# Two transformer blocks, one with mixture of experts, one with gated feed-forward

A Trainium2 kernel in raw Bass, and a series of changes to it. Each change is traced through the code, then its result is given.

The kernel runs two transformer blocks over 256 tokens of width 1024, the first ending in a mixture of 32 experts and the second in a gated feed-forward with a three-tap convolution. A schedule lists the steps, and each engine walks it in its own instruction stream, with counting semaphores as the only order between engines. In `moe()` a loop of `passes * QUADS` trips handles four experts at a time: the tensor engine gathers tokens into banks 0 and 1, runs the up matmuls into bank 2, uses bank 3 for transposes, runs the down matmuls into banks 0 and 1, and scatters into banks 4 to 7. The scalar and vector engines evacuate those banks, and all three engines report through semaphores, six of which the tensor engine raises by one ahead of the loop. The feed-forward alternates two pairs of banks in the same manner, with `ff_conv` raised by one at its start.

## The inputs

The reference program's inputs, by name, type and shape:

~~~text
x: float32 [1, 256, 1024]
positions: int32 [1, 256]
norm1_g: float32 [1, 1024]
w_in: float32 [1, 1024, 7752]
sgu_norm_g: float32 [1, 1024]
sgu_w: float32 [1, 8, 128, 128]
sgu_b: float32 [1, 8, 128]
w_branch_a: float32 [1, 1024, 1024]
w_branch_b: float32 [1, 1024, 1024]
w_out: float32 [1, 1024, 1024]
norm2_g: float32 [1, 1024]
w_router_group: float32 [1, 1024, 4]
b_router_group: float32 [1, 4]
w_router_expert: float32 [1, 1024, 32]
b_router_expert: float32 [1, 32]
w_expert_in: float32 [1, 32, 1024, 512]
w_expert_out: float32 [1, 32, 256, 1024]
norm_f_g: float32 [1024]
ln1_2: float32 [1, 1024]
w_in_2: float32 [1, 1024, 5380]
b_f_2: float32 [1, 4]
sinks_2: float32 [1, 8]
w_pa_2: float32 [1, 256, 1024]
w_pb_2: float32 [1, 256, 1024]
w_pc_2: float32 [1, 512, 1024]
w_o_2: float32 [1, 1024, 1024]
ln2_2: float32 [1, 1024]
w_up_2: float32 [1, 1024, 5632]
conv_w_2: float32 [1, 3, 5632]
conv_b_2: float32 [1, 5632]
w_down_2: float32 [1, 2816, 1024]
rel_bias_2: float32 [32, 12]
ln_f_2: float32 [1024]
~~~

## The kernel

This version passes the check below. Parts that the changes do not touch are left out, as marked.

~~~python
import numpy as np
import concourse.bass as bass
from concourse import mybir
from contextlib import ExitStack
P = 128
S = 256
NT = S // P
D = 1024
KT = D // P
HEADS = 8
IDX_HEADS = 8
IDX_DIM = 64
SELECT = 64
GROUPS = 4
PER_GROUP = 8
EXPERTS = 32
FE = 256
BANK = 512
UNIT = 512
SLOTS = 6
QUAD = 4
CAP = P // QUAD
QUADS = EXPERTS // QUAD
HEADS_A, HEADS_B, HEADS_C = 4, 4, 8
HD2 = 64
FFN_TILES = 22
FFN_UNITS = FFN_TILES // 2
WINDOW = 128
NEG = -1e30
EPS = 1e-6
SCALE1 = 128 ** -0.5
SCALE2 = HD2 ** -0.5
SKEW = P + S
# ... lines 34 to 61 left out
def schedule():
    units, steps = [], []
    def unit(name, i, fills, dmas=1):
        units.append({"name": name, "i": i, "dmas": dmas})
        n = len(units) - 1
        out = []
        for k, f in enumerate(fills):
            out.append({"op": "pj", "kind": name, "i": f, "unit": n, "first": k == 0})
        return out
    def at(kind, i=0):
        steps.append({"op": "at", "kind": kind, "i": i})
# ... lines 73 to 136 left out
    for h in range(heads + 1):
# ... lines 138 to 143 left out
        if h >= 1:
            at("av", HEADS + h - 1)
    assert not gates
    steps.extend(unit("pab", 0, [], 2))
    pc = unit("pc", 0, [0, 1, 2, 3, 4, 5, 6, 7, 8, 9, 10, 11], 2)
# ... lines 149 to 162 left out
    for n, u in enumerate(units):
        u["slot"] = n % SLOTS
        in_slot[u["slot"]] = in_slot.get(u["slot"], 0) + 16 * u["dmas"]
        u["loaded"] = in_slot[u["slot"]]
        u["read"] = max([s["n"] + 1 for s in steps if s["op"] == "pj" and (s["unit"] == n or s.get("also") == n)])
    return units, units_one, steps, counts, where
def two_blocks(nc, a, out):
    fp32, i32 = mybir.dt.float32, mybir.dt.int32
    ALU = mybir.AluOpType
    ACT = mybir.ActivationFunctionType
    X = mybir.AxisListType.X
    units, units_one, steps, counts, where = schedule()
    ctx = ExitStack()
    with ctx:
        def sb(name, shape, dt=fp32):
            return ctx.enter_context(nc.sbuf_tensor(name, shape, dt))
        def sem(name):
            return ctx.enter_context(nc.semaphore(name))
# ... lines 181 to 229 left out
        def cell(n):
            used[0] += n
            return small[:, used[0] - n:used[0]]
# ... lines 233 to 258 left out
        ps = ctx.enter_context(nc.psum_tensor("ps", [P, 8, BANK], fp32))
        bias_rows = nc.dram_tensor("bias_rows", [12, P, SKEW], fp32).ap()
# ... lines 261 to 284 left out
        pick_ready, gate_pick_ready = sem("pick_ready"), sem("gate_pick_ready")
        gather_a, gather_b, spread_full, spread_ready = sem("gather_a"), sem("gather_b"), sem("spread_full"), sem("spread_ready")
        xg_a, xg_b, up_a, up_full = sem("xg_a"), sem("xg_b"), sem("up_a"), sem("up_full")
        silu_ready, act_ready, act_tr, actf_ready = sem("silu_ready"), sem("act_ready"), sem("act_tr"), sem("actf_ready")
        down_a, down_b, y_a, y_b, scattered = sem("down_a"), sem("down_b"), sem("y_a"), sem("y_b"), sem("scattered")
        moe_h, between_ready = sem("moe_h"), sem("between_ready")
        logf_ready, exp_f, ln_f, forget_ready, cum_ready = sem("logf_ready"), sem("exp_f"), sem("ln_f"), sem("forget_ready"), sem("cum_ready")
        esink_ready = sem("esink_ready")
        ff_up_in = [sem(f"ff_up_in{n}") for n in range(2)]
        ff_down_in = [sem(f"ff_down_in{n}") for n in range(2)]
        ff_up, ff_tap, ff_half, ff_conv, ff_silu, ff_act, ff_down = sem("ff_up"), sem("ff_tap"), sem("ff_half"), sem("ff_conv"), sem("ff_silu"), sem("ff_act"), sem("ff_down")
        y_ready, y_out = sem("y_ready"), sem("y_out")
        block = ctx.enter_context(nc.Block())
        class Chain:
            def __init__(self, eng, done):
                self.eng, self.done, self.n = eng, done, 0
            def step(self, ins):
                self.n += 1
                ins.then_inc(self.done, 1)
                self.eng.wait_ge(self.done, self.n)
        def pj_wait_free(eng, n):
            if n >= 4:
                eng.wait_ge(pj_free[n % 4], n // 4)
        def at_wait_free(eng, n):
            if n >= 4:
                eng.wait_ge(at_free[n % 4], n // 4)
        def wait_read(eng, op, kind, i):
            n = where[kind, i]
            for b in range(4):
                if n >= b:
                    eng.wait_ge((pj_free if op == "pj" else at_free)[b], (n - b) // 4 + 1)
        def col(tensor, base, u):
            if isinstance(u, int):
                return tensor[:, base + 2 * u:base + 2 * u + 1]
            return tensor[:, bass.ds(u * 2 + base, 1)]
        def slot(n):
            return ring[:, units[n]["slot"], :]
        def slot3(n, cols=UNIT):
            return slot(n)[:, 0:KT * cols].rearrange("p (k c) -> p k c", c=cols)
        def head2(h):
            if h < HEADS_A:
                return "a", h // 2, 2 + h // 2, h % 2, h * HD2, h
            if h < HEADS_A + HEADS_B:
                b = h - HEADS_A
                return "b", 4 + b // 2, 6 + b // 2, b % 2, 256 + b * HD2, b
            c = h - HEADS_A - HEADS_B
            return "c", 8 + c % 4, 12, c // 4, 512 + (c // 4) * HD2, HEADS_A + c
# ... lines 332 to 337 left out
        def _(eng):
# ... lines 339 to 393 left out
            for s in range(SLOTS):
                eng.wait_ge(pj_full, last_of[s])
            def load_quad(q, it):
                for s in range(3):
                    if it is not None:
                        eng.wait_ge((up_a, up_full, down_b)[s], it)
                    for j in range(QUAD):
                        e = slice(j, j + 1) if it is None else bass.ds(q * QUAD + j, 1)
                        if s < 2:
                            src = w_up[s][:, e, :, :].rearrange("p e k n -> p (e k) n")
# ... lines 404 to 408 left out
            load_quad(0, None)
            with eng.Fori(1, QUADS) as q:
                load_quad(q, q)
            eng.wait_ge(npass_ready, 1)
            passes = eng.value_load(npass_i[0:1, 0:1], min_val=1, max_val=S // CAP)
            with eng.If(passes > 1):
                with eng.Fori(1, passes) as r:
                    with eng.Fori(0, QUADS) as q:
                        load_quad(q, r * QUADS + q)
            eng.wait_ge(bias_out, 16)
            skewed = bass.AP(bias_rows.tensor, P - 1, [[SKEW - 1, P], [P * SKEW, 12], [1, S]])
            eng.dma_start(bias2, skewed).then_inc(bias_in, 16)
            for n in range(units_one, len(units)):
                if n < units_one + SLOTS:
                    s = units[n]["slot"] // 2
                    eng.wait_ge((up_a, up_full, down_b)[s], passes * QUADS)
                else:
                    eng.wait_ge(pj_full, units[n - SLOTS]["read"])
# ... lines 427 to 434 left out
            def load_ff(u, p, before):
                if before:
                    eng.wait_ge(ff_up, u - 1)
                cols = slice(u * 256, u * 256 + 256) if isinstance(u, int) else bass.ds(u * 256, 256)
                for b in range(2):
                    dst = ff_up_w[p][:, :, 2 * b:2 * b + 2, :].rearrange("p k m c -> p k (m c)")
                    eng.dma_start(dst, w_up2[b][:, :, cols]).then_inc(ff_up_in[p], 16)
                if before:
                    eng.wait_ge(ff_down, u - 1)
                rows = slice(2 * u, 2 * u + 2) if isinstance(u, int) else bass.ds(u * 2, 2)
                eng.dma_start(ff_down_w[p], w_down2[:, rows, :]).then_inc(ff_down_in[p], 16)
            load_ff(0, 0, False)
# ... lines 447 to 458 left out
        def _(eng):
            mm = eng.matmul
            eng.wait_ge(consts_ready, 3)
            def xf_wait(i):
                eng.wait_ge(xf_act, 4 * (i + 1))
                eng.wait_ge(xf_dve, 4 * (i + 1))
            def by_features(bank, c0, w, x=x_feat, kt=KT):
                for k in range(kt):
                    last = mm(ps[:, bank, c0:c0 + S], w(k), x[:, k, :], start=(k == 0), stop=(k == kt - 1))
                return last
            def by_tokens(bank, c0, n, t, w, x=x_feat, kt=KT):
                for k in range(kt):
                    last = mm(ps[:, bank, c0:c0 + n], x[:, k, t * P:(t + 1) * P], w(k), start=(k == 0), stop=(k == kt - 1))
                return last
            def fill_pj(s):
# ... lines 474 to 479 left out
                if kind == "router":
# ... lines 481 to 483 left out
                    return
                w = slot3(s["unit"]) if kind not in ("kiwi", "kvc", "pc") else None
                if kind == "kiwi":
                    w = slot3(s["unit"], 136)
# ... lines 488 to 610 left out
                        for j in range(t + 1):
                            mm(ps[:, bank, 32 * t:32 * t + 32], tri[:, j, t * P:(t + 1) * P], e_cell[0][:, j, :],
                               start=(j == 0), stop=(j == t))
                    for j in range(NT):
                        last = mm(ps[:, bank, 64:96], tri[:, 0, P:S], e_cell[0][:, j, :], start=(j == 0), stop=(j == 1))
                elif kind == "cum":
                    eng.wait_ge(logf_ready, 1)
                    lf = logf.rearrange("p (t h) -> p t h", t=NT)
                    for t in range(NT):
                        for j in range(t + 1):
                            last = mm(ps[:, bank, 4 * t:4 * t + 4], tri[:, j, t * P:(t + 1) * P], lf[:, j, :],
                                      start=(j == 0), stop=(j == t))
                elif kind == "cumrow":
                    lf = logf.rearrange("p (t h) -> p t h", t=NT)
                    for j in range(NT):
                        last = mm(ps[:, bank, 0:S], lf[:, j, i:i + 1].broadcast_to([P, P]), tri[:, j, :],
                                  start=(j == 0), stop=(j == 1))
                last.then_inc(at_full, 1)
            def norm(i):
                eng.wait_ge(xs_ready, NT * (i + 1))
                if i > 0:
                    for b in range(4):
                        fills = sum(1 for s in steps[:steps.index(cur)] if s["op"] == "pj" and s["n"] % 4 == b)
                        eng.wait_ge(pj_free[b], fills)
                for b in range(4):
                    for m in range(2):
                        for t in range(NT):
                            k = 2 * b + m
                            last = eng.transpose(ps[:, b, m * S + t * P:m * S + (t + 1) * P],
                                                 xs_tok[:, t, k * P:(k + 1) * P], ident[:, :])
                    last.then_inc(norm_tr, 1)
                xf_wait(i)
            def residual_into_psum():
                for t in range(NT):
                    for hf in range(2):
                        mm(ps[:, 4 + 2 * t + hf, :], ident[:, :], h_tok[:, t, hf * BANK:(hf + 1) * BANK],
                           start=True, stop=False, skip_group_check=True)
            def moe():
                for b in range(4):
                    fills = sum(1 for s in steps[:steps.index(cur)] if s["op"] == "at" and s["n"] % 4 == b)
                    eng.wait_ge(at_free[b], fills)
                eng.wait_ge(h_ready, 4)
                residual_into_psum()
                for primed in (y_a, y_b, act_ready, actf_ready, spread_full, scattered):
                    eng.sem_inc(primed, 1)
                eng.wait_ge(npass_ready, 1)
                passes = eng.value_load(npass_i[0:1, 0:1], min_val=1, max_val=S // CAP)
                with eng.Fori(0, passes) as r:
                    with eng.Fori(0, QUADS) as q:
                        it = r * QUADS + q
                        eng.wait_ge(pick_ready, it + 1)
                        eng.wait_ge(y_a, it + 1)
                        eng.wait_ge(y_b, it + 1)
                        for half in range(2):
                            for kk in range(4):
                                k = 4 * half + kk
                                for t in range(NT):
                                    last = mm(ps[:, half, kk * P:(kk + 1) * P], xs_tok[:, t, k * P:(k + 1) * P],
                                              pick[:, t, :, :].rearrange("p e c -> p (e c)"), start=(t == 0), stop=(t == 1))
                            last.then_inc((gather_a, gather_b)[half], 1)
                        eng.wait_ge(gate_pick_ready, it + 1)
                        eng.wait_ge(actf_ready, it + 1)
                        for t in range(NT):
                            last = eng.transpose(ps[:, 3, t * P:(t + 1) * P],
                                                 pick_gate[:, t, :, :].rearrange("p e c -> p (e c)"), ident[:, :])
                        last.then_inc(spread_full, 1)
                        eng.wait_ge(act_ready, it + 1)
                        for half in range(2):
                            eng.wait_ge((xg_a, xg_b)[half], it + 1)
                            eng.wait_ge(moe_in[half], it * (16 * QUAD) + 16 * QUAD)
                            for kk in range(4):
                                k = 4 * half + kk
                                for j in range(QUAD):
                                    last = mm(ps[CAP * j:CAP * (j + 1), 2, :], xg[:, k, CAP * j:CAP * (j + 1)],
                                              moe_up[half][:, j, kk, :], start=(k == 0), stop=(k == KT - 1),
                                              skip_group_check=True)
                            last.then_inc((up_a, up_full)[half], 1)
                        eng.wait_ge(act_ready, it + 2)
                        for f in range(2):
                            last = eng.transpose(ps[:, 3, S + f * P:S + (f + 1) * P], act_tok[:, f * P:(f + 1) * P], ident[:, :])
                        last.then_inc(act_tr, 1)
                        eng.wait_ge(actf_ready, it + 2)
                        eng.wait_ge(moe_in[2], it * (16 * QUAD) + 16 * QUAD)
                        for half in range(2):
                            for f in range(2):
                                for j in range(QUAD):
                                    last = mm(ps[CAP * j:CAP * (j + 1), half, :], act_feat[:, f, CAP * j:CAP * (j + 1)],
                                              moe_down[:, j, f, half * BANK:(half + 1) * BANK], start=(f == 0), stop=(f == 1),
                                              skip_group_check=True)
                            last.then_inc((down_a, down_b)[half], 1)
                        eng.wait_ge(spread_ready, it + 1)
                        for half in range(2):
                            eng.wait_ge((y_a, y_b)[half], it + 2)
                            for t in range(NT):
                                last = mm(ps[:, 4 + 2 * t + half, :], spread[:, t * P:(t + 1) * P],
                                          y_slots[:, half * BANK:(half + 1) * BANK], start=False, stop=False,
                                          skip_group_check=True)
                        last.then_inc(scattered, 1)
            def ffn():
                for b in range(4):
                    fills = sum(1 for s in steps[:steps.index(cur)] if s["op"] == "at" and s["n"] % 4 == b)
                    eng.wait_ge(at_free[b], fills)
                eng.wait_ge(h_ready, 8)
                residual_into_psum()
                eng.sem_inc(ff_conv, 1)
                def up(u, p, w):
                    eng.wait_ge(ff_up_in[p], w * 32 + 32)
                    if not isinstance(u, int):
                        eng.wait_ge(ff_conv, u)
                    for m in range(4):
                        for k in range(KT):
                            last = mm(ps[:, 2 * p + m // 2, (m % 2) * S:(m % 2 + 1) * S], ff_up_w[p][:, k, m, :],
                                      x_feat[:, k, :], start=(k == 0), stop=(k == KT - 1))
                    last.then_inc(ff_up, 1)
                def down(u, p, w):
                    eng.wait_ge(ff_down_in[p], w * 16 + 16)
                    eng.wait_ge(ff_act, u + 1)
                    for m in range(2):
                        for t in range(NT):
                            for hf in range(2):
                                last = mm(ps[:, 4 + 2 * t + hf, :], act_ff[:, p, m, t * P:(t + 1) * P],
                                          ff_down_w[p][:, m, hf * BANK:(hf + 1) * BANK], start=False, stop=False,
                                          skip_group_check=True)
                    last.then_inc(ff_down, 1)
                up(0, 0, 0)
                with eng.Fori(0, (FFN_UNITS - 1) // 2) as i:
                    up(i * 2 + 1, 1, i)
                    down(i * 2, 0, i)
                    up(i * 2 + 2, 0, i + 1)
                    down(i * 2 + 1, 1, i)
                down(FFN_UNITS - 1, 0, (FFN_UNITS - 1) // 2)
            for cur in steps:
                if cur["op"] == "pj":
                    fill_pj(cur)
                elif cur["op"] == "at":
                    fill_at(cur)
                elif cur["op"] == "norm":
                    norm(cur["i"])
                elif cur["op"] == "moe":
                    moe()
                elif cur["op"] == "ffn":
                    ffn()
        @block.scalar
        def _(eng):
            act = eng.activation
            chain = Chain(eng, act_done)
            x_view = a["x"][0].rearrange("(t p) d -> p t d", p=P)
            for t in range(NT):
                eng.dma_start(h_tok[:, t, :], x_view[:, t, :]).then_inc(x_in, 16)
            eng.dma_start(pos_i, a["positions"][0:1, :].broadcast_to([P, S])).then_inc(pos_in, 16)
            eng.dma_start(freq, a["c_freq"]).then_inc(pos_in, 16)
            conv_w = a["conv_w_2"][0].rearrange("w (f p) -> w f p", p=P)
# ... lines 763 to 779 left out
            def square_sums(of, count):
                eng.wait_ge(of, count)
                for t in range(NT):
                    act(xs_tok[:, t, :], h_tok[:, t, :], ACT.Square, accum_out=ss[:, t:t + 1]).then_inc(squares, 1)
            def norm(i):
                square_sums(*((x_in, 16 * NT), (h_ready, 4), (between_ready, NT), (h_ready, 8))[i])
                g0 = (C_G1, C_G2, C_LN1, C_LN2)[i]
                if i == 0:
                    eng.wait_ge(vec_ready, 2)
                for b in (0, 2):
                    eng.wait_ge(norm_tr, 4 * i + b + 1)
                    for m in range(2):
                        k = 2 * b + m
                        act(x_feat[:, k, :], ps[:, b, m * S:(m + 1) * S], ACT.Copy, scale=vec[:, g0 + k:g0 + k + 1]).then_inc(xf_act, 1)
            def evac_pj(s):
# ... lines 795 to 797 left out
                two = src.rearrange("p (m t) -> p m t", m=2)
                if kind in ("v", "sv", "su", "ga", "gb", "g2", "kvc", "qka", "vaqb", "kbvb", "qc") and not (kind == "kvc" and i == 0):
                    eng.wait_ge(pj_full, n + 1)
                if kind == "v":
# ... lines 802 to 843 left out
                    act(sgu_wt[:, 4 * i:4 * i + 4, :], src.rearrange("p (g t) -> p g t", g=4), ACT.Copy).then_inc(free, 1)
                elif kind == "qk":
                    eng.wait_ge(lmax_ready, i + 1)
                    c = (i % 2) * 2
                    act(lp[:, i % 2, 0:P], lp[:, i % 2, 0:P], ACT.Exp, bias=nmax[:, c:c + 1], accum_out=sums[:, c:c + 1])
                    act(lp[:, i % 2, P:384], lp[:, i % 2, P:384], ACT.Exp, bias=nmax[:, c + 1:c + 2],
                        accum_out=sums[:, c + 1:c + 2]).then_inc(exp_done, 1)
                    if i >= HEADS and head2(i - HEADS)[0] == "c":
                        hc = i - HEADS - HEADS_A - HEADS_B
                        for t in range(NT):
                            act(esink[:, c + t:c + t + 1], sinks[:, hc:hc + 1], ACT.Exp, bias=nmax[:, c + t:c + t + 1]).then_inc(esink_ready, 1)
                elif kind == "pt":
                    eng.wait_ge(at_full, n + 1)
                    if i >= 2:
                        eng.wait_ge(at_full, where["av", i - 2] + 1)
                    act(ptb[:, i % 2, :], src[:, 0:384], ACT.Copy).then_inc(free, 1)
                elif kind == "av":
                    eng.wait_ge(at_full, n + 1)
                    if i < HEADS:
                        act(q_feat[:, i, :], src[:, 0:S], ACT.Copy).then_inc(free, 1)
                    else:
                        kind2, qt, _, half, _, _ = head2(i - HEADS)
                        f = {"a": qt, "b": qt - 2, "c": qt - 4}[kind2]
                        rows = slice(half * HD2, half * HD2 + HD2)
                        act(o2_feat[rows, f, :], ps[rows, 4 + n % 4, 0:S], ACT.Copy).then_inc(free, 1)
            def trig():
                eng.wait_ge(ang_ready, 1)
                act(sin_t, ang, ACT.Sin).then_inc(trig_ready, 1)
                eng.wait_ge(ang_ready, 2)
                act(cos_t, turns, ACT.Sin).then_inc(trig_ready, 1)
            def router():
                eng.wait_ge(router_exp, 1)
                act(g_cell[1], g_cell[0], ACT.Exp).then_inc(router_exp, 1)
                eng.wait_ge(router_exp, 3)
                act(one_cell[4], one_cell[3], ACT.Exp).then_inc(router_exp, 1)
            def moe():
                eng.wait_ge(h_ready, 4)
                eng.dma_start(wide_g, a["norm_f_g"].unsqueeze(0).broadcast_to([P, D])).then_inc(normf_in, 16)
                eng.wait_ge(npass_ready, 1)
                passes = eng.value_load(npass_i[0:1, 0:1], min_val=1, max_val=S // CAP)
                with eng.Fori(0, passes) as r:
                    with eng.Fori(0, QUADS) as q:
                        it = r * QUADS + q
                        eng.wait_ge(spread_full, it + 2)
                        eng.wait_ge(scattered, it + 1)
                        act(spread, ps[:, 3, 0:S], ACT.Copy).then_inc(spread_ready, 1)
                        eng.wait_ge(up_full, it + 1)
                        act(silu_g, ps[:, 2, 0:S], ACT.Silu).then_inc(silu_ready, 1)
                        eng.wait_ge(act_tr, it + 1)
                        act(act_feat, ps[:, 3, S:2 * S].rearrange("p (f c) -> p f c", f=2), ACT.Copy).then_inc(actf_ready, 1)
                        eng.wait_ge(down_a, it + 1)
                        act(y_slots[:, 0:BANK], ps[:, 0, :], ACT.Copy).then_inc(y_a, 1)
                eng.wait_ge(scattered, passes * QUADS + 1)
                for hf in range(2):
                    act(h_tok[:, 0, hf * BANK:(hf + 1) * BANK], ps[:, 4 + hf, :], ACT.Copy).then_inc(moe_h, 1)
            def log_sigmoid():
                eng.wait_ge(exp_f, 1)
                act(lf2, logf, ACT.Exp, scale=-1.0).then_inc(exp_f, 1)
                eng.wait_ge(exp_f, 3)
                act(lf2, lf2, ACT.Ln).then_inc(ln_f, 1)
            def ffn():
                def unit(u, p, first):
                    eng.wait_ge(ff_up, u + 1)
                    if not first:
                        eng.wait_ge(ff_act, u - 1)
                    for m in range(4):
                        at = (m // 2) * FFN_TILES + m % 2
                        last = act(conv[:, p, m, :], ps[:, 2 * p + m // 2, (m % 2) * S:(m % 2 + 1) * S], ACT.Identity,
                                   bias=col(vec, C_CONVB + at, u), scale=col(vec, C_TAP2 + at, u))
                    last.then_inc(ff_tap, 1)
                    eng.wait_ge(ff_conv, u + 2)
                    act(silu_ff[:, p, :], conv[:, p, 0:2, :].rearrange("p m t -> p (m t)"), ACT.Silu).then_inc(ff_silu, 1)
                unit(0, 0, True)
                unit(1, 1, True)
                with eng.Fori(0, (FFN_UNITS - 3) // 2) as i:
                    unit(i * 2 + 2, 0, False)
                    unit(i * 2 + 3, 1, False)
                unit(FFN_UNITS - 1, 0, False)
                eng.wait_ge(ff_down, FFN_UNITS)
                for hf in range(2):
                    act(h_tok[:, 0, hf * BANK:(hf + 1) * BANK], ps[:, 4 + hf, :], ACT.Copy).then_inc(y_out, 1)
            for s in steps:
                if s["op"] == "norm":
                    norm(s["i"])
                    if s["i"] == 0:
                        trig()
                elif s["op"] == "pj":
                    evac_pj(s)
                    if s["kind"] == "router":
                        router()
                    if s["kind"] == "kvc" and s["i"] == 0:
                        log_sigmoid()
                elif s["op"] == "at":
                    evac_at(s)
                elif s["op"] == "moe":
                    moe()
                elif s["op"] == "ffn":
                    ffn()
                elif s["op"] == "between":
                    square_sums(moe_h, 4)
                elif s["op"] == "last":
                    square_sums(y_out, 4)
        @block.vector
        def _(eng):
            tt, ts, stt = eng.tensor_tensor, eng.tensor_scalar, eng.scalar_tensor_tensor
            chain = Chain(eng, dve_done)
            step = chain.step
            def newton(y, m, tmp):
                step(tt(tmp, y, y, ALU.mult))
                step(tt(tmp, tmp, m, ALU.mult))
                step(ts(tmp, tmp, -0.5, 1.5, ALU.mult, ALU.add))
                step(tt(y, y, tmp, ALU.mult))
            def norm(i):
                eng.wait_ge(pow_ready, i + 1 + (i >= 2))
# ... lines 958 to 970 left out
            def vectors():
                for i, (c, r) in enumerate(((0, P), (P, 88))):
                    n = where["vec", i]
                    eng.wait_ge(at_full, n + 1)
                    step(eng.tensor_copy(vec[:, c:c + r], ps[:, 4 + n % 4, 0:r]))
                    eng.sem_inc(at_free[n % 4], 1)
                    eng.sem_inc(vec_ready, 1)
# ... lines 978 to 1018 left out
            def evac_pj(s):
# ... lines 1020 to 1027 left out
                elif kind in ("qi", "q", "k"):
                    eng.wait_ge(pj_full, n + 1)
                    rope(n, 2, kind == "qi")
                elif kind == "wa" or (kind == "pc" and i % 3 == 0):
                    eng.wait_ge(pj_full, n + 1)
                    j = i if kind == "wa" else i // 3
# ... lines 1034 to 1037 left out
                    eng.sem_inc(free, 1)
                elif kind == "wb" or kind == "pc":
                    eng.wait_ge(pj_full, n + 1)
                    j = i if kind == "wb" else i // 3
                    g = gate_sv if kind == "wb" or i % 3 == 1 else gate_ga
                    step(stt(g[:, 2 * j:2 * j + 2, :], g[:, 2 * j:2 * j + 2, :], 1.0, two, ALU.add, ALU.mult))
                    eng.sem_inc(free, 1)
# ... lines 1045 to 1089 left out
                def first_maximum(dst, x, m):
                    step(eng.tensor_reduce(m, x, X, ALU.max))
                    step(tt(dst, x, wide(m, EXPERTS), ALU.is_equal))
                    step(tt(dst, dst, both(falling[:, :], EXPERTS), ALU.mult))
                    step(eng.tensor_reduce(best, dst, X, ALU.max))
                    step(tt(dst, dst, wide(best, EXPERTS), ALU.is_equal))
# ... lines 1096 to 1205 left out
                    eng.sem_inc(free, 1)
                    eng.sem_inc(forget_ready, 1)
            def topk():
                eng.sem_inc(score_ready, 1)
                eng.wait_ge(causal_ready, 1)
                for r in range(SELECT // 8):
                    for t, (c0, c1) in enumerate(((0, P), (P, 384))):
                        src = (score if r == 0 else work)[:, c0:c1]
                        last = eng.max(m8[:, 8 * t:8 * t + 8], src)
                    step(last)
                    for t, (c0, c1) in enumerate(((0, P), (P, 384))):
                        src = (score if r == 0 else work)[:, c0:c1]
                        last = eng.match_replace(work[:, c0:c1], m8[:, 8 * t:8 * t + 8], src, -3e38)
                    step(last)
                step(ts(key_mask, work, -2e38, None, ALU.is_le))
                step(ts(key_mask, key_mask, 1.0, -NEG, ALU.subtract, ALU.mult))
                eng.sem_inc(picked, 1)
            def sgunorm():
                for f in range(4):
                    n = where["sv", f]
                    eng.wait_ge(pj_free[n % 4], n // 4 + 1)
                st = sgu_st.rearrange("p (t h s) -> p t h s", t=NT, h=2)
                for t in range(NT):
                    for hf in range(2):
                        last = eng.bn_stats(st[:, t, hf, :], sv_tok[:, t, hf * BANK:(hf + 1) * BANK])
                step(last)
                mv = sgu_mv.rearrange("p (t s) -> p t s", t=NT)
                for t in range(NT):
                    last = eng.bn_aggr(mv[:, t, :], st[:, t, :, :])
                step(last)
                step(ts(ms, mv[:, :, 1], EPS, None, ALU.add))
                eng.sem_inc(sgu_var, 1)
                eng.wait_ge(sgu_pow, 1)
                newton(rstd, ms, nwt)
                for t in range(NT):
                    ts(sv_tok[:, t, :], sv_tok[:, t, :], mv[:, t, 0:1], rstd[:, t:t + 1], ALU.subtract, ALU.mult).then_inc(sgu_normed, 1)
            def moe():
                eng.wait_ge(npass_ready, 1)
                passes = eng.value_load(npass_i[0:1, 0:1], min_val=1, max_val=S // CAP)
                rank, gate = e_cell[7], e_cell[6]
                with eng.Fori(0, passes) as r:
                    with eng.Fori(0, QUADS) as q:
                        it = r * QUADS + q
                        eng.wait_ge(spread_full, it + 1)
                        slots = iota32[:, :].unsqueeze(1).broadcast_to([P, QUAD, CAP])
                        for t in range(NT):
                            of = rank[:, t, bass.ds(q * QUAD, QUAD)].unsqueeze(2).broadcast_to([P, QUAD, CAP])
                            last = tt(pick[:, t, :, :], slots, of, ALU.is_equal)
                        last.then_inc(pick_ready, 1)
                        eng.wait_ge(pick_ready, it + 1)
                        for t in range(NT):
                            of = gate[:, t, bass.ds(q * QUAD, QUAD)].unsqueeze(2).broadcast_to([P, QUAD, CAP])
                            last = tt(pick_gate[:, t, :, :], pick[:, t, :, :], of, ALU.mult)
                        last.then_inc(gate_pick_ready, 1)
                        for half in range(2):
                            eng.wait_ge((gather_a, gather_b)[half], it + 1)
                            g2 = vec[:, C_G2 + 4 * half:C_G2 + 4 * half + 4].unsqueeze(2).broadcast_to([P, 4, P])
                            tt(xg[:, 4 * half:4 * half + 4, :], ps[:, half, :].rearrange("p (k c) -> p k c", k=4), g2,
                               ALU.mult).then_inc((xg_a, xg_b)[half], 1)
                        eng.wait_ge(silu_ready, it + 1)
                        tt(act_tok, silu_g, ps[:, 2, S:2 * S], ALU.mult).then_inc(act_ready, 1)
                        eng.wait_ge(down_b, it + 1)
                        eng.tensor_copy(y_slots[:, BANK:2 * BANK], ps[:, 1, :]).then_inc(y_b, 1)
                    ts(rank.rearrange("p t e -> p (t e)"), rank.rearrange("p t e -> p (t e)"), float(CAP), None,
                       ALU.subtract).then_inc(pos_updated, 1)
                    eng.wait_ge(pos_updated, r + 1)
                eng.wait_ge(scattered, passes * QUADS + 1)
                for hf in range(2):
                    eng.tensor_copy(h_tok[:, 1, hf * BANK:(hf + 1) * BANK], ps[:, 6 + hf, :]).then_inc(moe_h, 1)
            def ffn():
                def unit(u, p, first=False):
                    eng.wait_ge(ff_tap, u + 1)
                    for d, tap in ((1, C_TAP1), (2, C_TAP0)):
                        for m in range(4):
                            w = col(vec, tap + (m // 2) * FFN_TILES + m % 2, u)
                            part = conv[:, p, m, d:S]
                            src = ps[:, 2 * p + m // 2, (m % 2) * S:(m % 2 + 1) * S - d]
                            last = stt(part, src, w, part, ALU.mult, ALU.add)
                        last.then_inc((ff_half, ff_conv)[d - 1], 1)
                        if d == 1:
                            eng.wait_ge(ff_half, u + 1)
                    eng.wait_ge(ff_silu, u + 1)
                    if not first:
                        eng.wait_ge(ff_down, u - 1)
                    tt(act_ff[:, p, :, :].rearrange("p m t -> p (m t)"), silu_ff[:, p, :],
                       conv[:, p, 2:4, :].rearrange("p m t -> p (m t)"), ALU.mult).then_inc(ff_act, 1)
                unit(0, 0, True)
                unit(1, 1, True)
                with eng.Fori(0, (FFN_UNITS - 3) // 2) as i:
                    unit(i * 2 + 2, 0)
                    unit(i * 2 + 3, 1)
                unit(FFN_UNITS - 1, 0)
                eng.wait_ge(ff_down, FFN_UNITS)
                for hf in range(2):
                    eng.tensor_copy(h_tok[:, 1, hf * BANK:(hf + 1) * BANK], ps[:, 6 + hf, :]).then_inc(y_out, 1)
            def between_norm():
                eng.wait_ge(pow_ready, 3)
                newton(rstd, ms, nwt)
                eng.wait_ge(normf_in, 16)
                for t in range(NT):
                    stt(h_tok[:, t, :], h_tok[:, t, :], rstd[:, t:t + 1], wide_g, ALU.mult, ALU.mult).then_inc(between_ready, 1)
            def last_norm():
                eng.wait_ge(pow_ready, 6)
                newton(rstd, ms, nwt)
                eng.wait_ge(lnf_in, 16)
                for t in range(NT):
                    stt(xs_tok[:, t, :], h_tok[:, t, :], rstd[:, t:t + 1], wide_g, ALU.mult, ALU.mult).then_inc(y_ready, 1)
            for s in steps:
                if s["op"] == "norm":
                    norm(s["i"])
# ... lines 1316 to 1337 left out
            def select(out, in_, compare, fill, base, pattern, per_partition):
                return eng.affine_select(out=out, in_=in_, compare_op=compare, fill=fill, base=base,
                                         pattern=pattern, channel_multiplier=per_partition)
# ... lines 1341 to 1350 left out
            def power(i):
                eng.wait_ge(squares, NT * (i + 1))
                step(eng.tensor_scalar(ms, ss, 1.0 / D, EPS, ALU.mult, ALU.add))
                eng.tensor_tensor(rstd, ms, half_neg, ALU.pow).then_inc(pow_ready, 1)
# ... lines 1355 to 1405 left out
def kernel(**inputs):
# ... lines 1407 to 1410 left out
    for name, value in list(inputs.items()) + list(shape_constants().items()):
        v = np.ascontiguousarray(value)
        arrays[f"in_{name}"] = v
        args[name] = nc.dram_tensor(f"in_{name}", v.shape, mybir.dt.from_np(v.dtype), kind="ExternalInput").ap()
    y = nc.dram_tensor("out_y", (1, S, D), mybir.dt.float32, kind="ExternalOutput").ap()
# ... lines 1416 to 1419 left out
~~~

## The check

Each version is built for the chip and then run in the instruction-level simulator with its race detector on. The run must end, and the outputs must be finite and agree with the reference within bounds. A version can fail by a data race (a PSUM bank conflict among them), a semaphore race, a deadlock, NaN or inf, wrong values, a read of memory that it has not written, or a refusal by the build. The simulator fills memory that was never written with NaN and refuses most reads of bytes that still belong to an earlier tile.

## Change 1, to the kernel above

~~~diff
--- before.py
+++ after.py
@@ -669,12 +669,12 @@
                                               pick[:, t, :, :].rearrange("p e c -> p (e c)"), start=(t == 0), stop=(t == 1))
                             last.then_inc((gather_a, gather_b)[half], 1)
                         eng.wait_ge(gate_pick_ready, it + 1)
-                        eng.wait_ge(actf_ready, it + 1)
+                        eng.wait_ge(actf_ready, it)
                         for t in range(NT):
                             last = eng.transpose(ps[:, 3, t * P:(t + 1) * P],
                                                  pick_gate[:, t, :, :].rearrange("p e c -> p (e c)"), ident[:, :])
                         last.then_inc(spread_full, 1)
-                        eng.wait_ge(act_ready, it + 1)
+                        eng.wait_ge(act_ready, it)
                         for half in range(2):
                             eng.wait_ge((xg_a, xg_b)[half], it + 1)
                             eng.wait_ge(moe_in[half], it * (16 * QUAD) + 16 * QUAD)
~~~

In the tensor engine's `moe()` loop, the waits on `actf_ready` before the `pick_gate` transposes and on `act_ready` before the up matmuls ask for `it` instead of `it + 1`. Two things are to be checked: whether the copy into `act_feat` has finished reading bank 3 before those transposes write it, and whether the multiply into `act_tok` has finished reading bank 2 before those matmuls overwrite it.

Bank 3 is read in each trip by the copy into `spread` and then by the copy into `act_feat`, which adds one to `actf_ready`. With the unit from `eng.sem_inc(primed, 1)`, the counter stands at `it + 1` once the copies of trips 0 to `it - 1` are done. The new wait asks for one less. In trip `it - 1`, however, the tensor engine has already passed `eng.wait_ge(actf_ready, it + 2)`, which for that trip is `it + 1`, and `eng.wait_ge(spread_ready, it + 1)` for the other reader. In trip 0 no copy has run, and the old count of 1 was the engine's own unit.

Bank 2 is read by the `ACT.Silu` copy and then, behind `silu_ready`, by `tt(act_tok, silu_g, ps[:, 2, S:2 * S], ALU.mult)`, which adds one to `act_ready`. Trip 2 has passed `eng.wait_ge(act_ready, it + 2)` at 4, which is the unit plus the multiplies of trips 0, 1 and 2. Trip 3 now asks for 3, already exceeded. In trip 0 the old count of 1 on `act_ready` was again the engine's own unit. From trip 1 on, each lowered wait is implied by a stricter one earlier on the same engine.

Verdict: it passes the check.

Result: the version passed the check.

## Change 2, to the kernel above

~~~diff
--- before.py
+++ after.py
@@ -651,8 +651,6 @@
                     eng.wait_ge(at_free[b], fills)
                 eng.wait_ge(h_ready, 4)
                 residual_into_psum()
-                for primed in (y_a, y_b, act_ready, actf_ready, spread_full, scattered):
-                    eng.sem_inc(primed, 1)
                 eng.wait_ge(npass_ready, 1)
                 passes = eng.value_load(npass_i[0:1, 0:1], min_val=1, max_val=S // CAP)
                 with eng.Fori(0, passes) as r:
~~~

The loop in the tensor engine's `moe()` that adds one to `y_a`, `y_b`, `act_ready`, `actf_ready`, `spread_full` and `scattered` is removed, and every wait keeps its threshold. Two things are to be checked: whether the final `scattered` waits for `passes * QUADS + 1` can be met by the loop's own increments, and whether each first-iteration wait on these semaphores can be met by an increment issued ahead of it.

`last.then_inc(scattered, 1)` runs once per trip, so the loop yields `passes * QUADS` increments, 8 when `passes` is 1. The scalar and vector engines each end with `eng.wait_ge(scattered, passes * QUADS + 1)`, which asks for 9. That count cannot be met, but both waits stand behind the loop, so the first trip decides earlier.

In trip 0 the vector engine begins with `eng.wait_ge(spread_full, it + 1)`, a wait for 1, ahead of the compare that writes `pick` and raises `pick_ready`. The increment of `spread_full` follows the `pick_gate` transposes on the tensor engine. Those stand behind `eng.wait_ge(pick_ready, it + 1)`, also a wait for 1.

Both counters are 0. The tensor engine waits for `pick_ready`, which the vector engine raises only after `spread_full`, which the tensor engine raises only after `pick_ready`. The scalar engine asks `spread_full` for 2, and `load_quad` for the second quad asks `up_a` for 1, so both stop behind the same circle. The tensor engine's waits for 1 on `y_a` and `y_b` are never reached.

Verdict: it deadlocks.

Result: the version deadlocked.

~~~text
DeadlockException: Deadlock detected!
simulate(): machine quiescent with 17 timeline(s) still parked — deadlock:
  core 0 I-1380: parked on SemWait { wait: SyncWait { sync_type: semaphore, id: 166, ant_name: Some("pick_ready"), wait_mode: sem_ge_reg, wait_value: None, wait_reg: Some("PE_tmp_1376") }, receive_overhead_ns: 12 }
  core 0 I-2678: parked on SemWait { wait: SyncWait { sync_type: semaphore, id: 170, ant_name: Some("spread_full"), wait_mode: sem_ge_reg, wait_value: None, wait_reg: Some("Activation_tmp_2674") }, receive_overhead_ns: 4 }
  core 0 I-4481: parked on SemWait { wait: SyncWait { sync_type: semaphore, id: 132, ant_name: Some("squares"), wait_mode: sem_ge_imm, wait_value: Some(6), wait_reg: None }, receive_overhead_ns: 35 }
[cut]
~~~

## Change 3, on top of change 1

~~~diff
--- before.py
+++ after.py
@@ -651,16 +651,14 @@
                     eng.wait_ge(at_free[b], fills)
                 eng.wait_ge(h_ready, 4)
                 residual_into_psum()
-                for primed in (y_a, y_b, act_ready, actf_ready, spread_full, scattered):
-                    eng.sem_inc(primed, 1)
                 eng.wait_ge(npass_ready, 1)
                 passes = eng.value_load(npass_i[0:1, 0:1], min_val=1, max_val=S // CAP)
                 with eng.Fori(0, passes) as r:
                     with eng.Fori(0, QUADS) as q:
                         it = r * QUADS + q
                         eng.wait_ge(pick_ready, it + 1)
-                        eng.wait_ge(y_a, it + 1)
-                        eng.wait_ge(y_b, it + 1)
+                        eng.wait_ge(y_a, it)
+                        eng.wait_ge(y_b, it)
                         for half in range(2):
                             for kk in range(4):
                                 k = 4 * half + kk
@@ -685,11 +683,11 @@
                                               moe_up[half][:, j, kk, :], start=(k == 0), stop=(k == KT - 1),
                                               skip_group_check=True)
                             last.then_inc((up_a, up_full)[half], 1)
-                        eng.wait_ge(act_ready, it + 2)
+                        eng.wait_ge(act_ready, it + 1)
                         for f in range(2):
                             last = eng.transpose(ps[:, 3, S + f * P:S + (f + 1) * P], act_tok[:, f * P:(f + 1) * P], ident[:, :])
                         last.then_inc(act_tr, 1)
-                        eng.wait_ge(actf_ready, it + 2)
+                        eng.wait_ge(actf_ready, it + 1)
                         eng.wait_ge(moe_in[2], it * (16 * QUAD) + 16 * QUAD)
                         for half in range(2):
                             for f in range(2):
@@ -700,7 +698,7 @@
                             last.then_inc((down_a, down_b)[half], 1)
                         eng.wait_ge(spread_ready, it + 1)
                         for half in range(2):
-                            eng.wait_ge((y_a, y_b)[half], it + 2)
+                            eng.wait_ge((y_a, y_b)[half], it + 1)
                             for t in range(NT):
                                 last = mm(ps[:, 4 + 2 * t + half, :], spread[:, t * P:(t + 1) * P],
                                           y_slots[:, half * BANK:(half + 1) * BANK], start=False, stop=False,
@@ -712,11 +710,10 @@
                     eng.wait_ge(at_free[b], fills)
                 eng.wait_ge(h_ready, 8)
                 residual_into_psum()
-                eng.sem_inc(ff_conv, 1)
                 def up(u, p, w):
                     eng.wait_ge(ff_up_in[p], w * 32 + 32)
-                    if not isinstance(u, int):
-                        eng.wait_ge(ff_conv, u)
+                    if not isinstance(u, int) or u >= 2:
+                        eng.wait_ge(ff_conv, u - 1)
                     for m in range(4):
                         for k in range(KT):
                             last = mm(ps[:, 2 * p + m // 2, (m % 2) * S:(m % 2 + 1) * S], ff_up_w[p][:, k, m, :],
@@ -884,8 +881,8 @@
                 with eng.Fori(0, passes) as r:
                     with eng.Fori(0, QUADS) as q:
                         it = r * QUADS + q
-                        eng.wait_ge(spread_full, it + 2)
-                        eng.wait_ge(scattered, it + 1)
+                        eng.wait_ge(spread_full, it + 1)
+                        eng.wait_ge(scattered, it)
                         act(spread, ps[:, 3, 0:S], ACT.Copy).then_inc(spread_ready, 1)
                         eng.wait_ge(up_full, it + 1)
                         act(silu_g, ps[:, 2, 0:S], ACT.Silu).then_inc(silu_ready, 1)
@@ -893,7 +890,7 @@
                         act(act_feat, ps[:, 3, S:2 * S].rearrange("p (f c) -> p f c", f=2), ACT.Copy).then_inc(actf_ready, 1)
                         eng.wait_ge(down_a, it + 1)
                         act(y_slots[:, 0:BANK], ps[:, 0, :], ACT.Copy).then_inc(y_a, 1)
-                eng.wait_ge(scattered, passes * QUADS + 1)
+                eng.wait_ge(scattered, passes * QUADS)
                 for hf in range(2):
                     act(h_tok[:, 0, hf * BANK:(hf + 1) * BANK], ps[:, 4 + hf, :], ACT.Copy).then_inc(moe_h, 1)
             def log_sigmoid():
@@ -911,7 +908,7 @@
                         last = act(conv[:, p, m, :], ps[:, 2 * p + m // 2, (m % 2) * S:(m % 2 + 1) * S], ACT.Identity,
                                    bias=col(vec, C_CONVB + at, u), scale=col(vec, C_TAP2 + at, u))
                     last.then_inc(ff_tap, 1)
-                    eng.wait_ge(ff_conv, u + 2)
+                    eng.wait_ge(ff_conv, u + 1)
                     act(silu_ff[:, p, :], conv[:, p, 0:2, :].rearrange("p m t -> p (m t)"), ACT.Silu).then_inc(ff_silu, 1)
                 unit(0, 0, True)
                 unit(1, 1, True)
@@ -1246,7 +1243,7 @@
                 with eng.Fori(0, passes) as r:
                     with eng.Fori(0, QUADS) as q:
                         it = r * QUADS + q
-                        eng.wait_ge(spread_full, it + 1)
+                        eng.wait_ge(spread_full, it)
                         slots = iota32[:, :].unsqueeze(1).broadcast_to([P, QUAD, CAP])
                         for t in range(NT):
                             of = rank[:, t, bass.ds(q * QUAD, QUAD)].unsqueeze(2).broadcast_to([P, QUAD, CAP])
@@ -1269,7 +1266,7 @@
                     ts(rank.rearrange("p t e -> p (t e)"), rank.rearrange("p t e -> p (t e)"), float(CAP), None,
                        ALU.subtract).then_inc(pos_updated, 1)
                     eng.wait_ge(pos_updated, r + 1)
-                eng.wait_ge(scattered, passes * QUADS + 1)
+                eng.wait_ge(scattered, passes * QUADS)
                 for hf in range(2):
                     eng.tensor_copy(h_tok[:, 1, hf * BANK:(hf + 1) * BANK], ps[:, 6 + hf, :]).then_inc(moe_h, 1)
             def ffn():
~~~

The initial increments of the six `moe()` semaphores and of `ff_conv` are removed, and the waits that counted them are lowered by one. Two things are to be checked: whether every wait on those semaphores still demands the same number of real completions, and whether `pick` is free to be written when the vector engine's first `spread_full` wait asks for zero.

Each counter loses one standing unit. The waits on `y_a` and `y_b`, the later waits on `act_ready` and `actf_ready`, the waits on `spread_full` and `scattered`, and the two final `scattered` waits each drop by one, so they name the same completions. The early `eng.wait_ge(actf_ready, it)` and `eng.wait_ge(act_ready, it)` keep their text and now demand `it` real completions, one more from trip 1 on; trip `it - 1` has already waited for exactly `it` on both. For `ff_conv`, the scalar engine still needs `u + 1` units, and `up` still needs units 0 to `u - 2`, the last of which used the same banks.

`pick` is read by the gather matmuls and by the `pick_gate` product, both behind `pick_ready` at `it + 1`, so in trip 0 neither can precede the write. In later trips `spread_full` at `it` means the transposes of trip `it - 1` are complete. They follow that trip's wait on `gate_pick_ready`, which the `pick_gate` product raises, and that trip's gather matmuls, and the Trainium skill's page "TensorE: Matmul & The Clock Gate" has matmuls complete in program order. The rewrite therefore meets no reader.

Verdict: it passes the check.

Result: the version passed the check.

## Change 4, on top of change 3

~~~diff
--- before.py
+++ after.py
@@ -683,7 +683,7 @@
                                               moe_up[half][:, j, kk, :], start=(k == 0), stop=(k == KT - 1),
                                               skip_group_check=True)
                             last.then_inc((up_a, up_full)[half], 1)
-                        eng.wait_ge(act_ready, it + 1)
+                        eng.wait_ge(act_ready, it + 2)
                         for f in range(2):
                             last = eng.transpose(ps[:, 3, S + f * P:S + (f + 1) * P], act_tok[:, f * P:(f + 1) * P], ident[:, :])
                         last.then_inc(act_tr, 1)
~~~

The tensor engine's wait on `act_ready` before it transposes `act_tok` asks for `it + 2` instead of `it + 1`. Two things are to be checked: whether the vector engine's multiplies into `act_tok` can bring `act_ready` to that count before the transposes are issued, and whether the vector engine can reach its next such multiply without increments the tensor engine issues after this wait.

In this version no unit is added to `act_ready` ahead of the loop. Its increments come from `tt(act_tok, silu_g, ps[:, 2, S:2 * S], ALU.mult).then_inc(act_ready, 1)`, one per trip. In trip 0 the tensor engine issues the up matmuls, and the vector engine multiplies and brings the counter to 1. The wait ahead of the `act_tok` transposes now asks for `0 + 2`, so it needs the multiply of trip 1.

After its trip 0 multiply the vector engine stands at `eng.wait_ge(down_b, it + 1)`, a wait for 1, ahead of the copy into `y_slots` and of everything in trip 1. `down_b` is raised by the down matmuls, which the tensor engine issues after the `act_ready` wait.

The circle is closed: the tensor engine holds at `act_ready` 1 against 2, and the vector engine holds at `down_b` 0 against 1. The scalar engine is no way out, since it waits for `act_tr` at 1, raised by the very transposes behind the stuck wait. No engine moves again.

Verdict: it deadlocks.

Result: the version deadlocked.

~~~text
DeadlockException: Deadlock detected!
simulate(): machine quiescent with 24 timeline(s) still parked — deadlock:
  core 0 I-1445: parked on DeviceAcquire { device: Engine { engine: PE, component: WAIT_STAGE }, role: OTHER, parts: DeviceParts { mask: 65535, mode: 0 } }
  core 0 I-1445: parked on SemWait { wait: SyncWait { sync_type: semaphore, id: 177, ant_name: Some("act_ready"), wait_mode: sem_ge_reg, wait_value: None, wait_reg: Some("PE_tmp_1442") }, receive_overhead_ns: 29 }
  core 0 I-1446: parked on DeviceAcquire { device: Engine { engine: PE, component: WAIT_STAGE }, role: OTHER, parts: DeviceParts { mask: 65535, mode: 0 } }
  core 0 I-1448: parked on DeviceAcquire { device: Engine { engine: PE, component: WAIT_STAGE }, role: OTHER, parts: DeviceParts { mask: 65535, mode: 0 } }
[cut]
~~~

## Change 5, to the kernel above

~~~diff
--- before.py
+++ after.py
@@ -659,8 +659,8 @@
                     with eng.Fori(0, QUADS) as q:
                         it = r * QUADS + q
                         eng.wait_ge(pick_ready, it + 1)
-                        eng.wait_ge(y_a, it + 1)
-                        eng.wait_ge(y_b, it + 1)
+                        eng.wait_ge(y_a, it)
+                        eng.wait_ge(y_b, it)
                         for half in range(2):
                             for kk in range(4):
                                 k = 4 * half + kk
~~~

The tensor engine's waits on `y_a` and `y_b` before the gather matmuls in `moe()` ask for `it` instead of `it + 1`. Two things are to be checked: whether banks 0 and 1 are free of earlier readers when the first iteration's gather writes them, and whether both copies into `y_slots` have finished reading those banks before each later gather overwrites them.

The unit that `eng.sem_inc(primed, 1)` gives `y_a` and `y_b` comes from the tensor engine itself, ahead of the loop. In trip 0 the old count of 1 was therefore met without any reader having finished, and asking for 0 removes no order. The gather is still held by `eng.wait_ge(pick_ready, it + 1)`, raised by a vector instruction behind `npass_ready`. The loop's own readers of banks 0 and 1 wait for `gather_a`, `gather_b`, `down_a` and `down_b`, so none of them precedes that first gather.

In a later trip the last readers of the two banks are `act(y_slots[:, 0:BANK], ps[:, 0, :], ACT.Copy)` and `eng.tensor_copy(y_slots[:, BANK:2 * BANK], ps[:, 1, :])`, which raise `y_a` and `y_b`. Ahead of the scatter matmuls of trip `it - 1`, the tensor engine passes `eng.wait_ge((y_a, y_b)[half], it + 2)` for both halves, which there means `it + 1`: the unit plus `it` copies. For trip 1 that is 2, with both trip 0 copies finished, while the lowered wait asks for 1. The gather overwrites banks whose readers are done.

Verdict: it passes the check.

Result: the version passed the check.
